# Reordering the attention prologue: uq and ukv projections, sub-key transposes and the first two head steps on the tensor, scalar and vector engines

A Trainium2 kernel in raw Bass, reviewed for correctness before it was run.

## The reference

~~~python
import math
import jax, jax.numpy as jnp
from jax import lax
import numpy as np
D_MODEL = 1024
BATCH = 1
SEQ = 256
DEPTH = 2
N_META = 16
EPS = 1e-6
MASK_VALUE = -1e30
SWA_HEADS = 8
SWA_KV_HEADS = 2
SWA_HEAD_DIM = 64
SWA_WINDOW = 128
SWA_BLOCK = 128
MLA_HEADS = 8
MLA_Q_LORA = 384
MLA_KV_LORA = 256
MLA_NOPE_DIM = 64
MLA_ROPE_DIM = 32
MLA_V_DIM = 64
MLA_QUERY_BLOCK = 128
ROPE_THETA = 10000.0
ATTN_ALIGN = 128
ATTN_SPLITS = (SWA_HEADS * SWA_HEAD_DIM, SWA_KV_HEADS * SWA_HEAD_DIM, SWA_KV_HEADS * SWA_HEAD_DIM,
               MLA_Q_LORA, MLA_KV_LORA, MLA_ROPE_DIM)
ATTN_IN = sum(ATTN_SPLITS)
ATTN_MIX = SWA_HEADS * SWA_HEAD_DIM + MLA_HEADS * MLA_V_DIM
GLA_HEADS = 4
GLA_KEY_DIM = D_MODEL // 2
GLA_VALUE_DIM = D_MODEL
GLA_HEAD_K = GLA_KEY_DIM // GLA_HEADS
GLA_HEAD_V = GLA_VALUE_DIM // GLA_HEADS
GLA_GATE_RANK = 16
GLA_GATE_TAU = 16.0
GLA_CHUNK = 64
GLA_SPLITS = (GLA_KEY_DIM, GLA_KEY_DIM, GLA_VALUE_DIM, GLA_VALUE_DIM, GLA_GATE_RANK)
GLA_IN = sum(GLA_SPLITS)
PEER_N_KEYS = 128
PEER_EXPERTS = PEER_N_KEYS ** 2
PEER_HEADS = 8
PEER_TOPK = 16
PEER_KEY_DIM = 128
PEER_TOKEN_BLOCK = 256
N_ATTN_LAYERS = (DEPTH + 1) // 2
N_GLA_LAYERS = DEPTH // 2
kernel_name = "hybrid_swa_mla_gla_peer_meta"
def rmsnorm(x, g):
    xf = x.astype(jnp.float32)
    y = xf * lax.rsqrt(jnp.mean(xf * xf, axis=-1, keepdims=True) + EPS)
    return (y * g.astype(jnp.float32)).astype(x.dtype)
def split_cols(t, sizes):
    idx = [int(v) for v in np.cumsum(sizes)[:-1]]
    return jnp.split(t, idx, axis=-1)
def rope_tables(n, offset):
    pos = (jnp.arange(n) - offset).astype(jnp.float32)
    inv = ROPE_THETA ** (-jnp.arange(0, MLA_ROPE_DIM, 2, dtype=jnp.float32) / MLA_ROPE_DIM)
    ang = pos[:, None] * inv[None, :]
    return jnp.cos(ang), jnp.sin(ang)
def apply_rope(x, cos, sin):
    xf = x.astype(jnp.float32)
    x1, x2 = jnp.split(xf, 2, axis=-1)
    return jnp.concatenate([x1 * cos - x2 * sin, x2 * cos + x1 * sin], axis=-1).astype(x.dtype)
def swa_sink_attention(q, k, v, sinks, valid):
    B, Lp, Hq, d = q.shape
    nb = Lp // SWA_BLOCK
    G = Hq // SWA_KV_HEADS
    qb = q.reshape(B, nb, SWA_BLOCK, SWA_KV_HEADS, G, d)
    def with_prev(t):
        tb = t.reshape(t.shape[0], nb, SWA_BLOCK, *t.shape[2:])
        prev = jnp.concatenate([jnp.zeros_like(tb[:, :1]), tb[:, :-1]], axis=1)
        return jnp.concatenate([prev, tb], axis=2)
    kb = with_prev(k)
    vb = with_prev(v)
    validb = with_prev(valid[None])[0]
    q_idx = jnp.arange(SWA_BLOCK) + SWA_BLOCK
    k_idx = jnp.arange(2 * SWA_BLOCK)
    diff = q_idx[:, None] - k_idx[None, :]
    band = (diff >= 0) & (diff < SWA_WINDOW)
    mask = band[None] & validb[:, None, :]
    s = jnp.einsum('bnqhgd,bnkhd->bnhgqk', qb, kb).astype(jnp.float32) * (d ** -0.5)
    s = jnp.where(mask[None, :, None, None], s, MASK_VALUE)
    sink = jnp.broadcast_to(sinks.reshape(SWA_KV_HEADS, G).astype(jnp.float32)[None, None, :, :, None, None],
                            s.shape[:-1] + (1,))
    p = jax.nn.softmax(jnp.concatenate([s, sink], axis=-1), axis=-1)[..., :-1]
    o = jnp.einsum('bnhgqk,bnkhd->bnqhgd', p.astype(v.dtype), vb)
    return o.reshape(B, Lp, Hq * d)
def mla_attention(q_nope, q_rope, k_nope, k_rope, v, valid):
    B, Lp, H, _ = q_nope.shape
    nb = Lp // MLA_QUERY_BLOCK
    scale = (MLA_NOPE_DIM + MLA_ROPE_DIM) ** -0.5
    k_idx = jnp.arange(Lp)
    def block(i):
        start = i * MLA_QUERY_BLOCK
        qn = lax.dynamic_slice_in_dim(q_nope, start, MLA_QUERY_BLOCK, axis=1)
        qr = lax.dynamic_slice_in_dim(q_rope, start, MLA_QUERY_BLOCK, axis=1)
        s = (jnp.einsum('bqhd,bkhd->bhqk', qn, k_nope)
             + jnp.einsum('bqhd,bkd->bhqk', qr, k_rope)).astype(jnp.float32) * scale
        q_idx = start + jnp.arange(MLA_QUERY_BLOCK)
        mask = (k_idx[None, :] <= q_idx[:, None]) & valid[None, :]
        s = jnp.where(mask, s, MASK_VALUE)
        p = jax.nn.softmax(s, axis=-1).astype(v.dtype)
        return jnp.einsum('bhqk,bkhd->bqhd', p, v)
    o = lax.map(block, jnp.arange(nb))
    return jnp.transpose(o, (1, 0, 2, 3, 4)).reshape(B, Lp, H * MLA_V_DIM)
def attn_mixer(h, w_in, q_norm, w_uq, kv_norm, w_ukv, sinks, w_out):
    B, L, D = h.shape
    pad = (-L) % ATTN_ALIGN
    Lp = L + pad
    proj = jnp.pad(h @ w_in, ((0, 0), (pad, 0), (0, 0)))
    qa, ka, va, cq, ckv, kr = split_cols(proj, ATTN_SPLITS)
    valid = jnp.arange(Lp) >= pad
    o_a = swa_sink_attention(qa.reshape(B, Lp, SWA_HEADS, SWA_HEAD_DIM),
                             ka.reshape(B, Lp, SWA_KV_HEADS, SWA_HEAD_DIM),
                             va.reshape(B, Lp, SWA_KV_HEADS, SWA_HEAD_DIM), sinks, valid)
    qh = (rmsnorm(cq, q_norm) @ w_uq).reshape(B, Lp, MLA_HEADS, MLA_NOPE_DIM + MLA_ROPE_DIM)
    q_nope, q_rope = qh[..., :MLA_NOPE_DIM], qh[..., MLA_NOPE_DIM:]
    kvh = (rmsnorm(ckv, kv_norm) @ w_ukv).reshape(B, Lp, MLA_HEADS, MLA_NOPE_DIM + MLA_V_DIM)
    k_nope, v_b = kvh[..., :MLA_NOPE_DIM], kvh[..., MLA_NOPE_DIM:]
    cos, sin = rope_tables(Lp, pad)
    q_rope = apply_rope(q_rope, cos[:, None, :], sin[:, None, :])
    k_rope = apply_rope(kr, cos, sin)
    o_b = mla_attention(q_nope, q_rope, k_nope, k_rope, v_b, valid)
    o = jnp.concatenate([o_a, o_b], axis=-1)[:, pad:]
    return o @ w_out
def gla_mixer(h, w_in, w_gate, b_gate, out_norm, w_out):
    B, L, D = h.shape
    C = GLA_CHUNK
    pad = (-L) % C
    Lp = L + pad
    nc = Lp // C
    proj = jnp.pad(h @ w_in, ((0, 0), (pad, 0), (0, 0)))
    q, k, v, r, g1 = split_cols(proj, GLA_SPLITS)
    valid = (jnp.arange(Lp) >= pad).astype(jnp.float32)[None, :, None]
    log_a = jax.nn.log_sigmoid((g1 @ w_gate + b_gate).astype(jnp.float32)) / GLA_GATE_TAU
    qf = (q.astype(jnp.float32) * GLA_HEAD_K ** -0.5).reshape(B, nc, C, GLA_HEADS, GLA_HEAD_K)
    kf = (k.astype(jnp.float32) * valid).reshape(B, nc, C, GLA_HEADS, GLA_HEAD_K)
    vf = (v.astype(jnp.float32) * valid).reshape(B, nc, C, GLA_HEADS, GLA_HEAD_V)
    bcum = jnp.cumsum(log_a.reshape(B, nc, C, GLA_HEADS, GLA_HEAD_K), axis=2)
    q_dec = qf * jnp.exp(bcum)
    k_dec = kf * jnp.exp(-bcum)
    k_end = kf * jnp.exp(bcum[:, :, -1:] - bcum)
    chunk_decay = jnp.exp(bcum[:, :, -1])
    tri = jnp.tril(jnp.ones((C, C), dtype=bool))
    a = jnp.einsum('bnqhd,bnkhd->bnhqk', q_dec, k_dec)
    a = jnp.where(tri, a, 0.0)
    o_intra = jnp.einsum('bnhqk,bnkhe->bnqhe', a, vf)
    def step(state, inp):
        qd, ke, vc, dec = inp
        o = jnp.einsum('bqhd,bhde->bqhe', qd, state)
        state = dec[..., None] * state + jnp.einsum('bkhd,bkhe->bhde', ke, vc)
        return state, o
    state0 = jnp.zeros((B, GLA_HEADS, GLA_HEAD_K, GLA_HEAD_V), jnp.float32)
    xs = (jnp.moveaxis(q_dec, 1, 0), jnp.moveaxis(k_end, 1, 0),
          jnp.moveaxis(vf, 1, 0), jnp.moveaxis(chunk_decay, 1, 0))
    _, o_inter = lax.scan(step, state0, xs)
    o = (o_intra + jnp.moveaxis(o_inter, 0, 1)).reshape(B, Lp, GLA_HEADS, GLA_HEAD_V)
    o = rmsnorm(o, out_norm)
    rg = jax.nn.silu(r.astype(jnp.float32)).reshape(B, Lp, GLA_HEADS, GLA_HEAD_V)
    o = (o * rg).reshape(B, Lp, GLA_VALUE_DIM)[:, pad:].astype(h.dtype)
    return o @ w_out
def peer_ffn(h, w_query, sub_keys, expert_u, expert_v):
    B, L, D = h.shape
    T = B * L
    tb = PEER_TOKEN_BLOCK
    n_blocks = -(-T // tb)
    flat = jnp.pad(h.reshape(T, D), ((0, n_blocks * tb - T), (0, 0))).reshape(n_blocks, tb, D)
    k = PEER_TOPK
    def block(xb):
        q = (xb @ w_query).reshape(tb, PEER_HEADS, 2, PEER_KEY_DIM // 2)
        s = jnp.einsum('thpd,pnd->thpn', q, sub_keys).astype(jnp.float32)
        top_s, top_i = lax.top_k(s, k)
        cand_s = top_s[:, :, 0, :, None] + top_s[:, :, 1, None, :]
        cand_i = top_i[:, :, 0, :, None] * PEER_N_KEYS + top_i[:, :, 1, None, :]
        best_s, best_j = lax.top_k(cand_s.reshape(tb, PEER_HEADS, k * k), k)
        idx = jnp.take_along_axis(cand_i.reshape(tb, PEER_HEADS, k * k), best_j, axis=-1)
        gate = jax.nn.softmax(best_s, axis=-1)
        u = expert_u[idx]
        act = jax.nn.gelu(jnp.einsum('thkd,td->thk', u, xb).astype(jnp.float32))
        w = (gate * act).astype(xb.dtype)
        return jnp.einsum('thk,thkd->td', w, expert_v[idx])
    out = lax.map(block, flat).reshape(n_blocks * tb, D)[:T]
    return out.reshape(B, L, D)
def setup_inputs(seed: int = 0) -> dict:
    key = jax.random.key(seed)
    ks = jax.random.split(key, 22)
    def nrm(i, shape, scale):
        return jax.random.normal(ks[i], shape, jnp.float32) * scale
    NA, NG = N_ATTN_LAYERS, N_GLA_LAYERS
    return {
        "x": nrm(0, (BATCH, SEQ, D_MODEL), 1.0),
        "meta_tokens": nrm(1, (N_META, D_MODEL), 1.0),
        "attn_norm": 1.0 + nrm(2, (NA, D_MODEL), 0.02),
        "attn_w_in": nrm(3, (NA, D_MODEL, ATTN_IN), D_MODEL ** -0.5),
        "mla_q_norm": 1.0 + nrm(4, (NA, MLA_Q_LORA), 0.02),
        "mla_w_uq": nrm(5, (NA, MLA_Q_LORA, MLA_HEADS * (MLA_NOPE_DIM + MLA_ROPE_DIM)), MLA_Q_LORA ** -0.5),
        "mla_kv_norm": 1.0 + nrm(6, (NA, MLA_KV_LORA), 0.02),
        "mla_w_ukv": nrm(7, (NA, MLA_KV_LORA, MLA_HEADS * (MLA_NOPE_DIM + MLA_V_DIM)), MLA_KV_LORA ** -0.5),
        "swa_sinks": nrm(8, (NA, SWA_HEADS), 0.5),
        "attn_w_out": nrm(9, (NA, ATTN_MIX, D_MODEL), ATTN_MIX ** -0.5),
        "gla_norm": 1.0 + nrm(10, (NG, D_MODEL), 0.02),
        "gla_w_in": nrm(11, (NG, D_MODEL, GLA_IN), D_MODEL ** -0.5),
        "gla_w_gate": nrm(12, (NG, GLA_GATE_RANK, GLA_KEY_DIM), GLA_GATE_RANK ** -0.5),
        "gla_b_gate": nrm(13, (NG, GLA_KEY_DIM), 0.1),
        "gla_out_norm": 1.0 + nrm(14, (NG, GLA_HEAD_V), 0.02),
        "gla_w_out": nrm(15, (NG, GLA_VALUE_DIM, D_MODEL), GLA_VALUE_DIM ** -0.5),
        "ffn_norm": 1.0 + nrm(16, (DEPTH, D_MODEL), 0.02),
        "peer_w_query": nrm(17, (DEPTH, D_MODEL, PEER_HEADS * PEER_KEY_DIM), D_MODEL ** -0.5),
        "peer_sub_keys": nrm(18, (DEPTH, 2, PEER_N_KEYS, PEER_KEY_DIM // 2), (PEER_KEY_DIM // 2) ** -0.5),
        "peer_u": nrm(19, (DEPTH, PEER_EXPERTS, D_MODEL), D_MODEL ** -0.5),
        "peer_v": nrm(20, (DEPTH, PEER_EXPERTS, D_MODEL), (PEER_HEADS * PEER_TOPK) ** -0.5),
        "final_norm": 1.0 + nrm(21, (D_MODEL,), 0.02),
    }
def reference(x, meta_tokens, attn_norm, attn_w_in, mla_q_norm, mla_w_uq, mla_kv_norm, mla_w_ukv,
              swa_sinks, attn_w_out, gla_norm, gla_w_in, gla_w_gate, gla_b_gate, gla_out_norm, gla_w_out,
              ffn_norm, peer_w_query, peer_sub_keys, peer_u, peer_v, final_norm):
    B = x.shape[0]
    meta = jnp.broadcast_to(meta_tokens.astype(x.dtype)[None], (B, N_META, x.shape[-1]))
    h = jnp.concatenate([meta, x], axis=1)
    for layer in range(DEPTH):
        i = layer // 2
        if layer % 2 == 0:
            h = h + attn_mixer(rmsnorm(h, attn_norm[i]), attn_w_in[i], mla_q_norm[i], mla_w_uq[i],
                               mla_kv_norm[i], mla_w_ukv[i], swa_sinks[i], attn_w_out[i])
        else:
            h = h + gla_mixer(rmsnorm(h, gla_norm[i]), gla_w_in[i], gla_w_gate[i], gla_b_gate[i],
                              gla_out_norm[i], gla_w_out[i])
        h = h + peer_ffn(rmsnorm(h, ffn_norm[layer]), peer_w_query[layer], peer_sub_keys[layer],
                         peer_u[layer], peer_v[layer])
    return rmsnorm(h, final_norm)[:, N_META:]
_drawn_inputs = setup_inputs
def setup_inputs(seed=0):
    import zlib
    import numpy as np
    out = dict(_drawn_inputs(seed))
    spreads = {}
    factors = {'attn_norm': 5.688,
     'mla_q_norm': 8.0,
     'mla_kv_norm': 8.0,
     'swa_sinks': 64.0,
     'gla_norm': 2.686,
     'gla_out_norm': 19.144,
     'ffn_norm': 31.117,
     'final_norm': 7.555}
    for name, (base, spread) in spreads.items():
        noise = np.random.default_rng([zlib.crc32(name.encode()), seed]).standard_normal(out[name].shape)
        drawn = base * np.exp(spread * noise) if base else spread * noise
        out[name] = __import__('jax').numpy.asarray(drawn.astype(out[name].dtype))
    for name, factor in factors.items():
        out[name] = (out[name] * factor).astype(out[name].dtype)
    return out
~~~

## The kernel before

This version passed the check below.

Parts that the change does not touch are left out, as marked.

~~~python
import numpy as np
import concourse.bass as bass
from concourse import mybir
from contextlib import ExitStack
F32 = mybir.dt.float32
U32 = mybir.dt.uint32
ALU = mybir.AluOpType
ACT = mybir.ActivationFunctionType
AX = mybir.AxisListType.X
P = 128
D = 1024
KC = D // P
N_META, SEQ = 16, 256
NB = 3
ROWS = NB * P
PAD = ROWS - N_META - SEQ
LIVE = ROWS - PAD
EPS = 1e-6
NEG = -1e30
HEADS = 16
HALF = HEADS // 2
HD = 64
QD = 96
ROPE = 16
Q_LORA, KV_LORA = 384, 256
WINDOW = 128
GH, GK, GV = 4, 128, 256
GKD, GVD, RANK = GH * GK, GH * GV, 16
TAU = 16.0
CHUNK = 64
TOPK, N_KEYS, PH = 16, 128, 8
EXPERTS = N_KEYS * N_KEYS
TT = P // PH
RING = 8
GELU_C = 0.7978845608028654
FIRST_TILE = PAD // TT
WSLOTS = 2
CONST_PARTS = [("ident", P), ("row_token", P), ("token", 8), ("place", 112 + P), ("iota", 16), ("tri", P), ("after", P),
               ("chunks", 2), ("neghalf", 8), ("cos", NB * ROPE), ("sin", NB * ROPE), ("mask_swa", 432), ("mask_mla", 432)]
CONST_AT = {}
# ... lines 41 to 44 left out
CONST_COLS = _at
LIVE_CONSTS = CONST_AT["cos"][0]
SCORE_AT = {2: (0, 272), 0: (272, 16), 1: (288, 144)}
SCORES = 432
LIVE_AT = (0, N_META, N_META + P)
# ... lines 50 to 77 left out
class Steps:
    def __init__(self, eng, sem):
        self.eng, self.sem, self.n = eng, sem, 0
    def did(self, ins):
        ins.then_inc(self.sem, 1)
        self.n += 1
# ... lines 84 to 112 left out
UNITS = (
# ... lines 114 to 119 left out
UNIT_AT = {u: n for n, u in enumerate(UNITS)}
assert len(UNIT_AT) == len(UNITS)
WEIGHTS = [("in_mid", ("mid", 2)), ("in_low", ("low", 2)), ("in_qa", ("qa", 2)), ("uq", ("uq", 2, 1)), ("ukv", ("ukv", 2, 1)),
           ("attn_out0", ("ao", 2, 0)), ("attn_out1", ("ao", 2, 1))]
WEIGHTS += gla_weights(1, [0]) + gla_weights(2, [])
GROUP_AT = {g: n for n, (g, _) in enumerate(WEIGHTS)}
UNIT_BANKS = (5, 6, 7)
def build(nc, io):
    ctx = ExitStack()
    with ctx:
        def sb(name, shape, dt=F32):
            return ctx.enter_context(nc.sbuf_tensor(name, shape, dt))
        def sem(name):
            return ctx.enter_context(nc.semaphore(name))
# ... lines 134 to 146 left out
        onorm = sb("onorm", [P, GV])
        def part(t, at, *shape):
            n = int(np.prod(shape))
            ap = t[:, at:at + n]
# ... lines 151 to 158 left out
        bank = ctx.enter_context(nc.psum_tensor("bank", [P, 8 * 512], F32))
# ... lines 160 to 305 left out
        def at_least(eng, semaphore, n):
            if not (isinstance(n, int) and n <= 0):
                eng.wait_ge(semaphore, n)
        def pipeline(eng, head_step):
            head_step(0, 0, 0, (0, 1, 2))
            for latent in range(2):
# ... lines 312 to 318 left out
        KEY_BLOCKS = [(2, 1), (2, 2), (1, 1)]
        def live_parts(b):
            return P if b else N_META
        def unit_bank(u):
            return UNIT_BANKS[UNIT_AT[u] % 3]
        def wait_filled(eng, u):
            n = UNIT_AT[u]
            eng.wait_ge(filled[n % 3], n // 3 + 1)
        def wait_emptied(eng, u):
            n = UNIT_AT[u]
            eng.wait_ge(emptied[n % 3], n // 3 + 1)
        def is_emptied(ins, u):
            ins.then_inc(emptied[UNIT_AT[u] % 3], 1)
        PASSES = {1: [0, 1], 2: [2]}
# ... lines 333 to 339 left out
        NORMS = [(0, b) for b in range(3)] + [(1, b) for b in range(3)] + [(2, 0), (2, 1), (3, 1), (4, 2), (5, 2), (6, 1), (6, 2)]
# ... lines 341 to 343 left out
        def _(sp):
            sp.dma_start(h[PAD:P, 0, :], io["meta_tokens"]).then_inc(x_in, 16)
            sp.dma_start(h[:, 1:3, :], io["x"].rearrange("a (b p) d -> p (a b) d", p=P)).then_inc(x_in, 16)
            def load_gain(n):
# ... lines 348 to 372 left out
            sp.dma_start(acon, io["consts"][:, LIVE_CONSTS:CONST_COLS]).then_inc(small_in, 16)
            sp.dma_start(low_gain[:, 0:Q_LORA], io["mla_q_norm"].broadcast_to([P, Q_LORA])).then_inc(small_in, 16)
            sp.dma_start(low_gain[:, Q_LORA:], io["mla_kv_norm"].broadcast_to([P, KV_LORA])).then_inc(small_in, 16)
            sp.dma_start(sink[:, 0:HALF], io["swa_sinks"].broadcast_to([P, HALF])).then_inc(small_in, 16)
            for layer in range(2):
                sp.dma_start(cand[:, P * layer:P * layer + P].rearrange("n (s d) -> n s d", s=2),
                             io["peer_sub_keys"][layer].rearrange("s n d -> n s d")).then_inc(small_in, 16)
            load_group(1)
            sp.dma_start(g1w[:, :, :], io["gla_w_in"][0, :, 3072:3088].rearrange("(k p) n -> p k n", p=P)).then_inc(small_in, 16)
# ... lines 382 to 406 left out
        def _(pool):
# ... lines 408 to 427 left out
            root(small[:, 0:1], small[:, 3:4], 1)
            def gathers(g, par, layer, side=None, side_at=("v", 11)):
                pool.wait_ge(idx_ready, g + 1)
                pool.sem_inc(go["pool"], 1)
# ... lines 432 to 434 left out
                for kind, table, rows, used, landed in (("u", io["peer_u"], urow, u_used, u_in), ("v", io["peer_v"], vrow, v_used, v_in)):
                    for k in range(TOPK):
# ... lines 437 to 441 left out
                        if side and (kind, k) == side_at:
                            side()
            def gathers_pairs(g0, n, layer):
                with pool.Fori(0, n) as j:
                    for i in range(2):
# ... lines 447 to 463 left out
        def _(pe):
# ... lines 465 to 474 left out
            def transposes(u, sources, width=P, parts=P):
                b = begin(u)
                for i, src in enumerate(sources):
                    last = nc.tensor.transpose(bank[0:width, b * 512 + i * parts:b * 512 + (i + 1) * parts], src, ident[0:parts, 0:parts])
                end(last, u)
            def weights(name):
                n = GROUP_AT[name]
                pe.wait_ge(w_in[n % WSLOTS], 16 * (n // WSLOTS + 1))
                return wring[:, n % WSLOTS, :]
            def project(u, w, lhs, n_k, width, parts=P):
                b = begin(u)
                for k in range(n_k):
                    last = nc.tensor.matmul(bank[0:parts, b * 512:b * 512 + width], lhs(k), w(k), start=(k == 0), stop=(k == n_k - 1))
                end(last, u)
            def rows_T(b):
                return lambda k: hT[:, k, b * P:b * P + P]
            def live_T(b, first=0):
                return lambda k: hT[:, first + k, max(b * P, PAD):b * P + P]
            def tr_stream(name, n, b, src=None):
                src = src or (lambda c: hn[:, b, c * P:c * P + P])
                if n is not None:
                    wait_normed(pe, n, b)
                for half in range(2):
                    transposes((name, b, half), [src(4 * half + i) for i in range(4)])
            def group_cols(w, width):
                v = part(w, 0, KC, width)
                return lambda k: v[:, k, :]
            pe.wait_ge(con_in, 16)
            for b in range(NB):
                tr_stream("tr_attn", 0, b)
            for name, u, width in (("in_mid", "mid", 512), ("in_low", "low", 416), ("in_qa", "qa", 512)):
                w = weights(name)
                for b in range(NB):
                    if name == "in_mid":
                        for half in range(2):
                            wait_emptied(pe, ("tr_attn", b, half))
                    project((u, b), group_cols(w, width), live_T(b), KC, width, live_parts(b))
            pe.wait_ge(low_ready, 1)
            for b in range(NB):
                for half, cs in enumerate((range(0, 4), range(4, 5))):
                    n = live_parts(b)
                    transposes(("tr_low", b, half), [low[0:n, b, c * P:c * P + P] for c in cs], parts=n)
            w = part(weights("uq"), 0, Q_LORA // P, HALF * QD)
            for b in range(NB):
                for half in range(2):
                    wait_emptied(pe, ("tr_low", b, half))
                for half in range(2):
                    project(("uq", b, half), lambda k: w[:, k, 384 * half:384 * half + 384], live_T(b), 3, 384,
                            live_parts(b))
            def transpose_qk(hh, par):
                pe.wait_ge(staged, 2 * hh + 2)
                at_least(pe, qT_ready, hh)
                at_least(pe, kT_ready, hh)
                pe.sem_inc(go["pe"], 1)
                for i, st in enumerate((q_stage, k_stage)):
                    for b in range(NB):
                        n, a = live_parts(b), i * 512 + LIVE_AT[b]
                        last = nc.tensor.transpose(bank[0:QD, a:a + n], st[0:n, par, b, :], ident[0:n, 0:n])
                last.then_inc(transposed, 1)
            def head_scores(hh, par):
                pe.wait_ge(qT_ready, hh + 1)
                pe.wait_ge(kT_ready, hh + 1)
                at_least(pe, masked, NB * hh)
                pe.sem_inc(go["pe"], 1)
                for b in (2, 0, 1):
                    a, w = SCORE_AT[b]
                    last = nc.tensor.matmul(bk(2, a, a + w), qT_head[0:QD, par, LIVE_AT[b]:LIVE_AT[b] + P],
                                            kT_head[0:QD, par, 0:w], start=True, stop=True)
                last.then_inc(scored, 1)
            def transpose_probs(hh, par):
# ... lines 545 to 551 left out
                for b in range(NB):
                    a = SCORE_AT[b][0]
                    last = nc.tensor.transpose(bank[0:N_META, 2560 + b * P:2560 + b * P + P], prob[:, par, a:a + N_META], ident)
                last.then_inc(p_transposed, 1)
            def head_values(hh):
                pe.wait_ge(pt_low, hh + 2)
                pe.wait_ge(pt_high, hh + 2)
                pe.wait_ge(o_taken, hh + 1)
                pe.sem_inc(go["pe"], 1)
                for b in range(NB):
                    for kb in range(b + 1):
                        n = live_parts(kb)
                        at = KEY_BLOCKS.index((b, kb)) if kb else b
                        last = nc.tensor.matmul(bk(6, b * HD, b * HD + HD), probT[0:n, int(kb == 0), at * P:at * P + P],
                                                v_all[0:n, kb, hh, :], start=(kb == 0), stop=(kb == b))
                last.then_inc(pv_done, 1)
            def head_step(i, par, latent, live=range(-1, 3)):
                if 2 in live:
                    transpose_qk(i + 2, par)
                if 1 in live:
                    head_scores(i + 1, 1 - par)
                if -1 in live:
                    head_values(i - 1)
                if 0 in live:
                    transpose_probs(i, par)
            pe.wait_ge(heads_ready, 1)
            head_step(-2, 0, 0, (2,))
            w = part(weights("ukv"), 0, KV_LORA // P, D)
            for b in range(NB):
                for half in range(2):
                    project(("ukv", b, half), lambda k: w[:, k, 512 * half:512 * half + 512],
                            live_T(b, 3), 2, 512, live_parts(b))
            for layer in range(2):
                transposes(("sk", layer), [cand[:, layer * P:layer * P + P]])
            head_step(-1, 1, 0, (1, 2))
            pipeline(pe, head_step)
            pe.wait_ge(o_taken, HEADS + 1)
            for half in range(2):
                transposes(("tr_o", 0, half), [hn[0:N_META, 0, (4 * half + i) * P:(4 * half + i) * P + P] for i in range(4)],
                           parts=N_META)
            def out_project(b, i):
                project(("ao", b, i), group_cols(weights(f"attn_out{i}"), 512), rows_T(b), KC, 512)
            def expert_queries(b):
                tr_stream("tr_ffn0", 1, b)
                for i in range(2):
                    wait_emptied(pe, ("tr_ffn0", b, i))
                pe.wait_ge(wq0_in, 32)
                if b == 0:
                    for i in range(2):
                        u = begin(("pq0_rows", i))
                        for k in range(KC):
                            last = nc.tensor.matmul(bank[0:N_META, u * 512:u * 512 + 512], hT[:, k, PAD:P], wq0[:, i, k, :],
                                                    start=(k == 0), stop=(k == KC - 1))
                        end(last, ("pq0_rows", i))
                    for i in range(2):
                        wait_emptied(pe, ("pq0_rows", i))
# ... lines 608 to 613 left out
                for x in range(PH):
                    u = begin(("pq0", b, x))
                    for k in range(KC):
                        last = nc.tensor.matmul(bk(u, 0, P), wq0[:, x // 4, k, (x % 4) * P:(x % 4) * P + P],
                                                hT[:, k, b * P:b * P + P], start=(k == 0), stop=(k == KC - 1))
                    end(last, ("pq0", b, x))
            for half in range(2):
                wait_emptied(pe, ("tr_o", 0, half))
            out_project(0, 0)
            out_project(0, 1)
            for b in (1, 2):
                tr_stream("tr_o", None, b)
            expert_queries(0)
            def prepare(g, layer, b):
                pe.wait_ge(pick_ready, g + 1)
                pe.wait_ge(u_used, RING + TOPK * g)
                pe.sem_inc(go["pe"], 1)
                pe.wait_ge(qnow_ready, g + 1)
                pe.sem_inc(go["pe"], 1)
                nc.tensor.matmul(score, q_now[:, :], skT[:, layer, :], start=True, stop=True).then_inc(scores_ready, 1)
                for i in range(2):
                    last = nc.tensor.matmul(bk(i), pick_now[:, :], hn[:, b, 512 * i:512 * i + 512], start=True, stop=True)
# ... lines 636 to 755 left out
            for b in (1, 2):
                for half in range(2):
                    wait_emptied(pe, ("tr_o", b, half))
            out_project(1, 0)
            out_project(1, 1)
# ... lines 761 to 779 left out
            with pe.Fori(25, 32) as g:
                prepare(g + 1, 1, 2)
                mix(g)
            mix(32)
        @block.scalar
        def _(act):
            def copy_unit(u, dst, src=None, width=512, parts=P):
                b = unit_bank(u)
                wait_filled(act, u)
                is_emptied(nc.scalar.activation(dst, bank[0:parts, b * 512:b * 512 + width] if src is None else src(b),
                                                ACT.Copy), u)
            def take_T(name, b, chunks=((0, 4), (4, 8)), tokens=P):
                for half, (c0, c1) in enumerate(chunks):
                    n = c1 - c0
                    copy_unit((name, b, half), hT[:, c0:c1, b * P + P - tokens:b * P + P],
                              lambda u: bk(u, 0, n * tokens).rearrange("p (c n) -> p c n", c=n))
            act.sem_inc(pt_low, 1)
            for b in range(NB):
                take_T("tr_attn", b)
            for b in range(NB):
                take_T("tr_low", b, ((0, 4), (4, 5)), live_parts(b))
            act.wait_ge(sk_zero, 1)
            for layer in range(2):
                u = ("sk", layer)
                wait_filled(act, u)
                b = unit_bank(u)
                nc.scalar.activation(skT[0:64, layer, 0:P], bank[0:64, b * 512:b * 512 + P], ACT.Copy)
                is_emptied(nc.scalar.activation(skT[64:P, layer, P:2 * P], bank[64:P, b * 512:b * 512 + P], ACT.Copy), u)
            def take_qT(hh, par):
                act.wait_ge(transposed, hh + 3)
                nc.scalar.activation(qT_head[0:QD, par, :], bank[0:QD, 0:LIVE], ACT.Copy).then_inc(qT_ready, 1)
            def take_probT(hh):
                act.wait_ge(p_transposed, hh + 3)
                nc.scalar.activation(probT[:, 0], bk(4, 0, NB * P), ACT.Copy).then_inc(pt_low, 1)
            def exps(hh, par):
                act.wait_ge(nm_ready, hh + 1)
                act.sem_inc(go["act"], 1)
                nm = stat[:, par, 3:6]
                for b in range(NB):
                    a, w = SCORE_AT[b]
                    nc.scalar.activation(prob[:, par, a:a + w], prob[:, par, a:a + w], ACT.Exp, bias=nm[:, b:b + 1],
                                         accum_out=stat[:, par, 6 + b:7 + b])
                nc.scalar.activation(stat[:, par, 9:12], nm, ACT.Exp, bias=sink[:, bass.ds(hh, 1)]).then_inc(probs_ready, 1)
            def head_step(i, par, latent, live=range(-1, 3)):
                if 2 in live:
                    take_qT(i + 2, par)
                if 1 in live:
                    exps(i + 1, 1 - par)
                if 0 in live:
                    take_probT(i)
            head_step(-2, 0, 0, (2,))
            head_step(-1, 1, 0, (1, 2))
            pipeline(act, head_step)
            for b in range(NB):
                take_T("tr_o", b, tokens=live_parts(b))
            def take_queries(b):
                take_T("tr_ffn0", b)
                if b == 0:
                    for i in range(2):
                        copy_unit(("pq0_rows", i), q_rows[0:N_META, 512 * i:512 * i + 512], parts=N_META)
                    copy_unit(("pq0_T",), qT[:, 0:N_META * PH].rearrange("p (t h) -> p h t", h=PH),
                              lambda u: bk(u, 0, P).rearrange("p (h t) -> p h t", h=PH))
                    wait_emptied(act, ("pq0_T",))
                    return
                t0 = (b * P - PAD) * PH
                for x in range(PH):
                    copy_unit(("pq0", b, x), qT[:, t0:t0 + P * PH].rearrange("p (t h) -> p t h", h=PH)[:, :, x], width=P)
                wait_emptied(act, ("pq0", b, PH - 1))
            place_all = const("place")
            def prepare(g, tile):
                at_least(act, scores_ready, g)
                act.sem_inc(go["act"], 1)
                nc.scalar.activation(q_now[:, :], qT[:, bass.ds(P * tile, P)], ACT.Copy).then_inc(qnow_ready, 1)
            def gate_exps(g):
                act.wait_ge(best_ready, g + 1)
                nc.scalar.activation(gate_e[:, :], best[:, :], ACT.Exp, bias=z[:, 0:1], accum_out=z[:, 1:2]).then_inc(gate_exp, 1)
            def mix(g, j):
# ... lines 857 to 861 left out
                for k in range(TOPK):
                    nc.scalar.activation(wplace[:, k, :], place_all[:, bass.ds(112 - TT * j, P)], ACT.Copy,
                                         scale=wgt[:, k:k + 1]).then_inc(placed, 1)
            def gla(t, full):
                rest = PASSES[full][:-1]
                every = [full] + rest
                def take_g(u, dst, scale=1.0):
                    wait_filled(act, u)
                    is_emptied(nc.scalar.activation(dst, bk(unit_bank(u)), ACT.Copy, scale=scale), u)
                if t == 0:
                    for b in every:
# ... lines 873 to 961 left out
        def _(dve):
            v = nc.vector
            steps = Steps(dve, d_step)
            n_norm = [0]
            def unit_ap(u, a=0, b=512):
                wait_filled(dve, u)
                return bk(unit_bank(u), a, b)
# ... lines 969 to 978 left out
            def norm(n, blocks):
# ... lines 980 to 985 left out
                for b in blocks:
                    v.scalar_tensor_tensor(out=hn[:, b, :], in0=h[:, b, :], scalar=small[:, 3 + b:4 + b], in1=gain[:, :],
                                           op0=ALU.mult, op1=ALU.mult).then_inc(hn_ready, 1)
            dve.sem_inc(pt_high, 1)
            dve.sem_inc(o_taken, 1)
            dve.sem_inc(u_used, RING)
            steps.did(v.memset(g1T[0:32, :, :], 1.0))
            steps.did(v.memset(h[0:PAD, 0, :], 0.0))
            v.memset(skT[:, :, :], 0.0).then_inc(sk_zero, 1)
            dve.wait_ge(x_in, 32)
            steps.settle()
            norm(0, range(NB))
            dve.wait_ge(rows_zero, 5)
            for b in range(NB):
# ... lines 1000 to 1002 left out
                for to, a in ((k_all, 0), (v_all, P)):
                    steps.did(v.tensor_copy(to[0:n, b, 0:HALF, 0:HD].rearrange("p (g r) d -> p g r d", g=2),
                                            src[0:n, a:a + P].rearrange("p (g d) -> p g d", g=2).unsqueeze(2)
                                            .broadcast_to([n, 2, 4, HD])))
                is_emptied(v.tensor_copy(low[0:n, b, 0:256], src[0:n, 256:512]), u)
            for b in range(NB):
                u = ("low", b)
                n = live_parts(b)
                is_emptied(v.tensor_copy(low[0:n, b, 256:672], unit_ap(u, 0, 416)[0:n]), u)
            dve.wait_ge(small_in, SMALL_LOADS * 16)
            steps.did(v.memset(sink[:, HALF:HEADS], NEG))
            for b in range(NB):
                wait_emptied(dve, ("mid", b))
                wait_emptied(dve, ("low", b))
                squares(low[:, b, 0:Q_LORA], rt[:, 0:Q_LORA], small[:, 6 + b:7 + b])
                steps.settle()
                squares(low[:, b, Q_LORA:Q_LORA + KV_LORA], rt[:, 0:KV_LORA], small[:, 9 + b:10 + b])
                steps.settle()
            mean(small[:, 6:9], Q_LORA)
            mean(small[:, 9:12], KV_LORA)
            roots()
            for b in range(NB):
                for a, w, s in ((0, Q_LORA, 12), (Q_LORA, KV_LORA, 15)):
                    ap = low[:, b, a:a + w]
                    steps.did(v.scalar_tensor_tensor(out=ap, in0=ap, scalar=small[:, s + b:s + b + 1], in1=low_gain[:, a:a + w],
                                                     op0=ALU.mult, op1=ALU.mult))
            steps.settle()
            dve.sem_inc(low_ready, 1)
            def rotate(x1, x2, t, shape, dst1, dst2, wide):
                cos, sin = (acst(n).rearrange("p (b r) -> p b r", b=NB) for n in ("cos", "sin"))
                if len(shape) == 4:
                    cos, sin = (a.unsqueeze(2).broadcast_to(shape) for a in (cos, sin))
                for i, (x, y) in enumerate(((x1, cos), (x2, sin), (x2, cos), (x1, sin))):
                    steps.did(v.tensor_tensor(t[i], x, y, ALU.mult))
                steps.settle()
                steps.did(v.tensor_tensor(dst1, wide(t[0]), wide(t[1]), ALU.subtract))
                steps.did(v.tensor_tensor(dst2, wide(t[2]), wide(t[3]), ALU.add))
                steps.settle()
            n = NB * ROPE
            t = [rt[:, i * n:(i + 1) * n].rearrange("p (b r) -> p b r", b=NB) for i in range(4)]
            rotate(low[:, :, 640:656], low[:, :, 656:672], t, [P, NB, ROPE], k_mla[:, :, :, 64:80], k_mla[:, :, :, 80:96],
                   lambda a: a.unsqueeze(2).broadcast_to([P, NB, HALF, ROPE]))
            for b in range(NB):
                u = ("qa", b)
                n = live_parts(b)
                is_emptied(v.tensor_scalar(q_swa[0:n, b], unit_ap(u)[0:n].rearrange("p (h d) -> p h d", h=HALF), HD ** -0.5, None,
                                           ALU.mult), u)
            for b in range(NB):
                wait_emptied(dve, ("qa", b))
            dve.sem_inc(heads_ready, 1)
            steps.did(v.memset(hT[:, :, 0:PAD], 0.0))
            for b in range(NB):
                for i in range(2):
                    u = ("uq", b, i)
                    n = live_parts(b)
                    is_emptied(v.tensor_scalar(q_mla[0:n, b, 4 * i:4 * i + 4, :].rearrange("p h d -> p (h d)"),
                                               unit_ap(u, 0, 384)[0:n], QD ** -0.5, None, ALU.mult), u)
            for b in range(NB):
                for i in range(2):
                    wait_emptied(dve, ("uq", b, i))
            def take_kT(hh, par):
                dve.wait_ge(transposed, hh + 3)
                v.tensor_copy(kT_head[0:QD, par, :], bank[0:QD, 512:512 + LIVE]).then_inc(kT_ready, 1)
            def mask_scores(hh, par, latent):
                dve.wait_ge(p_transposed, hh + 1)
                dve.wait_ge(scored, hh + 1)
                dve.sem_inc(go["dve"], 1)
                for b in range(NB):
                    a, w = SCORE_AT[b]
                    v.tensor_tensor_reduce(out=prob[:, par, a:a + w], in0=bk(2, a, a + w),
                                           in1=masks[:, latent * SCORES + a:latent * SCORES + a + w], scale=1.0, scalar=-3e38, op0=ALU.add,
                                           op1=ALU.max, accum_out=stat[:, par, b:b + 1]).then_inc(masked, 1)
                dve.wait_ge(masked, NB * hh + NB)
                v.tensor_scalar(stat[:, par, 3:6], stat[:, par, 0:3], sink[:, bass.ds(hh, 1)], -1.0, ALU.max, ALU.mult)\
                    .then_inc(nm_ready, 1)
            def denominators(hh, par):
                dve.wait_ge(probs_ready, hh + 1)
                at_least(dve, o_taken, hh)
                dve.sem_inc(go["dve"], 1)
                v.tensor_tensor(stat[:, par, 12:15], stat[:, par, 6:9], stat[:, par, 9:12], ALU.add).then_inc(den_ready, 1)
                dve.wait_ge(den_ready, 2 * hh + 1)
                v.reciprocal(stat[:, par, 12:15], stat[:, par, 12:15]).then_inc(den_ready, 1)
            def take_values(hh, par):
                dve.wait_ge(den_ready, 2 * hh + 2)
                dve.wait_ge(pv_done, hh + 1)
                dve.sem_inc(go["dve"], 1)
                v.tensor_tensor(hn[:, :, bass.ds(hh * HD, HD)], bk(6, 0, NB * HD).rearrange("p (b d) -> p b d", b=NB),
                                stat[:, par, 12:15].unsqueeze(2).broadcast_to([P, NB, HD]), ALU.mult).then_inc(o_taken, 1)
            def take_probT(hh):
                dve.wait_ge(p_transposed, hh + 3)
                v.tensor_copy(probT[0:N_META, 1], bank[0:N_META, 2560:2560 + NB * P]).then_inc(pt_high, 1)
            def head_step(i, par, latent, live=range(-1, 3)):
                if 2 in live:
                    take_kT(i + 2, par)
                if 1 in live:
                    mask_scores(i + 1, 1 - par, latent)
                if 0 in live:
                    denominators(i, par)
                if -1 in live:
                    take_values(i - 1, 1 - par)
                if 0 in live:
                    take_probT(i)
            head_step(-2, 0, 0, (2,))
            n = NB * HALF * ROPE
            t = [rt[:, i * n:(i + 1) * n].rearrange("p (b h r) -> p b h r", b=NB, h=HALF) for i in range(4)]
            rotate(q_mla[:, :, :, 64:80], q_mla[:, :, :, 80:96], t, [P, NB, HALF, ROPE], q_mla[:, :, :, 64:80],
                   q_mla[:, :, :, 80:96], lambda a: a)
            for b in range(NB):
                for i in range(2):
                    u = ("ukv", b, i)
                    n = live_parts(b)
                    src = unit_ap(u)[0:n].rearrange("p (h d) -> p h d", h=4)
                    steps.did(v.tensor_copy(k_mla[0:n, b, 4 * i:4 * i + 4, 0:HD], src[:, :, 0:HD]))
                    is_emptied(v.tensor_copy(v_all[0:n, b, HALF + 4 * i:HALF + 4 * i + 4, :], src[:, :, HD:2 * HD]), u)
            for b in range(NB):
                for i in range(2):
                    wait_emptied(dve, ("ukv", b, i))
            dve.sem_inc(heads_ready, 1)
            head_step(-1, 1, 0, (1, 2))
            pipeline(dve, head_step)
            def add_to_h(u, b, i):
                hs = h[:, b, 512 * i:512 * i + 512]
                is_emptied(v.tensor_tensor(hs, hs, unit_ap(u), ALU.add), u)
            for i in range(2):
                add_to_h(("ao", 0, i), 0, i)
            for i in range(2):
                wait_emptied(dve, ("ao", 0, i))
            norm(1, [0])
            def ready_for_queries(b):
                for i in range(2):
                    add_to_h(("ao", b, i), b, i)
                for i in range(2):
                    wait_emptied(dve, ("ao", b, i))
                norm(1, [b])
            def best16(vals, rest_ap, values, indices, topk):
                topk.chain(v.max(values[:, 0:8], vals))
                topk.did(v.max_index(indices[:, 0:8], values[:, 0:8], vals))
                topk.chain(v.match_replace(rest_ap, values[:, 0:8], vals, -3e38))
                topk.chain(v.max(values[:, 8:16], rest_ap))
                topk.chain(v.max_index(indices[:, 8:16], values[:, 8:16], rest_ap))
            topk = Steps(dve, topk_step)
            mixs = Steps(dve, mix_step)
            def choose(g, layer):
                dve.wait_ge(scores_ready, g + 1)
                at_least(dve, idx_taken, g)
# ... lines 1148 to 1150 left out
                for s in range(2):
                    best16(score[:, s * P:s * P + P], rest[:, s, :], top[:, s, :], top_i[:, s, :], topk)
                topk.did(v.tensor_copy(top_f[:, :, :], top_i[:, :, :]))
                pair = cand[:, :].rearrange("p (a b) -> p a b", a=TOPK)
                topk.chain(v.tensor_tensor(pair, top[:, 0, :].unsqueeze(2).broadcast_to([P, TOPK, TOPK]),
                                           top[:, 1, :].unsqueeze(1).broadcast_to([P, TOPK, TOPK]), ALU.add))
                best16(cand[:, :], cand_rest[:, :], best, best_j, topk)
                topk.did(v.tensor_scalar(digit[:, 0, :], best_j[:, :], 4, None, ALU.logical_shift_right))
                topk.did(v.tensor_scalar(digit[:, 1, :], best_j[:, :], 15, None, ALU.bitwise_and))
                topk.chain(v.tensor_scalar(z[:, 0:1], best[:, 0:1], -1.0, None, ALU.mult))
                dve.sem_inc(best_ready, 1)
                topk.chain(v.tensor_copy(digit_f[:, :, :], digit[:, :, :]))
                topk.chain(v.tensor_tensor(onehot[:, :, :], digit_f[:, :, :].rearrange("p s k -> p (s k)").unsqueeze(2).broadcast_to([P, 2 * TOPK, TOPK]),
                                           const("iota").unsqueeze(1).broadcast_to([P, 2 * TOPK, TOPK]), ALU.is_equal))
                one = onehot[:, :, :].rearrange("p (s k) a -> p s k a", s=2)
                topk.chain(v.tensor_tensor(one, one, top_f[:, :, :].unsqueeze(2).broadcast_to([P, 2, TOPK, TOPK]), ALU.mult))
                topk.chain(v.tensor_reduce(out=picked[:, :, :].rearrange("p s k -> p (s k)"), in_=onehot[:, :, :], axis=AX, op=ALU.add))
                topk.chain(v.tensor_scalar(picked[:, 0, :], picked[:, 0, :], float(N_KEYS), float(layer * EXPERTS), ALU.mult, ALU.add))
# ... lines 1169 to 1174 left out
            def dot(g, slots):
                dve.wait_ge(xrep_ready, g + 1)
                dve.sem_inc(go["dve"], 1)
                for k in slots:
                    dve.wait_ge(u_in[k % RING], 16 * (2 * g + k // RING + 1))
                    v.tensor_tensor_reduce(out=urow[:, k % RING, :], in0=urow[:, k % RING, :], in1=xrep, scale=1.0, scalar=0.0,
                                           op0=ALU.mult, op1=ALU.add, accum_out=dots[:, k:k + 1]).then_inc(u_used, 1)
            def weigh(g):
                dve.wait_ge(u_used, RING + TOPK * (g + 1))
# ... lines 1184 to 1204 left out
            FIRST, SECOND = range(0, TOPK // 2), range(TOPK // 2, TOPK)
            def tile(g, b, layer, j, side=None):
                pick(g + 1, j)
                dot(g, SECOND)
# ... lines 1209 to 1214 left out
            def gla(t, full):
# ... lines 1216 to 1219 left out
                elif t == 1:
                    for b in every:
# ... lines 1222 to 1227 left out
                        wait_emptied(dve, u)
                        v.scalar_tensor_tensor(out=e, in0=l, scalar=TAU, in1=e, op0=ALU.mult, op1=ALU.subtract).then_inc(minus_abs, 1)
                    for b in every:
                        l, e = la[:, place_of(b, full), :], ex[:, place_of(b, full), :]
                        dve.wait_ge(gate_log, nth_gate(b))
                        v.scalar_tensor_tensor(out=l, in0=e, scalar=-1.0 / TAU, in1=l, op0=ALU.mult, op1=ALU.add).then_inc(decay_ready, 1)
                elif t == 2:
                    wait_emptied(dve, ("decay", full))
                    wait_emptied(dve, ("gq", full))
                    steps.chain(v.tensor_tensor(gq, gq, qdT, ALU.mult))
                    v.tensor_tensor(kd, gk[:, 0, :], kdT, ALU.mult).then_inc(kd_ready, 1)
                    dve.wait_ge(kd_ready, full)
                    for b in every:
                        k = gk[:, place_of(b, full), :]
                        wait_emptied(dve, ("gk", b))
                        v.tensor_tensor(k, k, ex[:, place_of(b, full), :], ALU.mult).then_inc(kend_ready, 1)
                elif t == 3:
                    u = ("att", full)
# ... lines 1246 to 1256 left out
                elif t == 5:
# ... lines 1258 to 1276 left out
                    steps.settle()
                    v.tensor_tensor(og, og, gr, ALU.mult).then_inc(og_ready, 1)
                elif t == 6:
                    for i in range(2):
# ... lines 1281 to 1284 left out
            def next_state(u, out, before, x, c):
# ... lines 1286 to 1288 left out
                if x % 2:
                    is_emptied(ins, u)
            wait_emptied(dve, ("sk", 0))
            wait_emptied(dve, ("sk", 1))
            pick(0, 7)
            choose(0, 0)
# ... lines 1295 to 1312 left out
SMALL_LOADS = 10
_INS = ["x", "meta_tokens", "attn_norm", "attn_w_in", "mla_q_norm", "mla_w_uq", "mla_kv_norm", "mla_w_ukv", "swa_sinks",
        "attn_w_out", "gla_norm", "gla_w_in", "gla_w_gate", "gla_b_gate", "gla_out_norm", "gla_w_out", "ffn_norm",
        "peer_w_query", "peer_sub_keys", "peer_u", "peer_v", "final_norm"]
def kernel(**inputs):
# ... lines 1318 to 1323 left out
    io = {n: nc.dram_tensor(n, a.shape, mybir.dt.from_np(a.dtype), kind="ExternalInput").ap() for n, a in arrays.items()}
    io["out"] = nc.dram_tensor("out", (1, SEQ, D), F32, kind="ExternalOutput").ap()
# ... lines 1326 to 1329 left out
~~~

## The change

The sliding-window heads need only the `qa` and `mid` projections, so their first two pipeline steps can start before the MLA projections. The change issues the first head step ahead of the `uq` projection and the second ahead of `ukv`. The projections then fill the gaps while the scalar and vector engines evacuate transposes, mask scores and take exponentials. The scalar engine's copies of the transposed sub-keys move behind its first two head steps to follow the new tensor order.

~~~diff
--- before.py
+++ after.py
@@ -513,15 +513,8 @@
             for b in range(NB):
                 for half, cs in enumerate((range(0, 4), range(4, 5))):
                     n = live_parts(b)
                     transposes(("tr_low", b, half), [low[0:n, b, c * P:c * P + P] for c in cs], parts=n)
-            w = part(weights("uq"), 0, Q_LORA // P, HALF * QD)
-            for b in range(NB):
-                for half in range(2):
-                    wait_emptied(pe, ("tr_low", b, half))
-                for half in range(2):
-                    project(("uq", b, half), lambda k: w[:, k, 384 * half:384 * half + 384], live_T(b), 3, 384,
-                            live_parts(b))
             def transpose_qk(hh, par):
                 pe.wait_ge(staged, 2 * hh + 2)
                 at_least(pe, qT_ready, hh)
                 at_least(pe, kT_ready, hh)
@@ -575,16 +568,23 @@
                 if 0 in live:
                     transpose_probs(i, par)
             pe.wait_ge(heads_ready, 1)
             head_step(-2, 0, 0, (2,))
+            w = part(weights("uq"), 0, Q_LORA // P, HALF * QD)
+            for b in range(NB):
+                for half in range(2):
+                    wait_emptied(pe, ("tr_low", b, half))
+                for half in range(2):
+                    project(("uq", b, half), lambda k: w[:, k, 384 * half:384 * half + 384], live_T(b), 3, 384,
+                            live_parts(b))
+            head_step(-1, 1, 0, (1, 2))
             w = part(weights("ukv"), 0, KV_LORA // P, D)
             for b in range(NB):
                 for half in range(2):
                     project(("ukv", b, half), lambda k: w[:, k, 512 * half:512 * half + 512],
                             live_T(b, 3), 2, 512, live_parts(b))
             for layer in range(2):
                 transposes(("sk", layer), [cand[:, layer * P:layer * P + P]])
-            head_step(-1, 1, 0, (1, 2))
             pipeline(pe, head_step)
             pe.wait_ge(o_taken, HEADS + 1)
             for half in range(2):
                 transposes(("tr_o", 0, half), [hn[0:N_META, 0, (4 * half + i) * P:(4 * half + i) * P + P] for i in range(4)],
@@ -797,15 +797,8 @@
             for b in range(NB):
                 take_T("tr_attn", b)
             for b in range(NB):
                 take_T("tr_low", b, ((0, 4), (4, 5)), live_parts(b))
-            act.wait_ge(sk_zero, 1)
-            for layer in range(2):
-                u = ("sk", layer)
-                wait_filled(act, u)
-                b = unit_bank(u)
-                nc.scalar.activation(skT[0:64, layer, 0:P], bank[0:64, b * 512:b * 512 + P], ACT.Copy)
-                is_emptied(nc.scalar.activation(skT[64:P, layer, P:2 * P], bank[64:P, b * 512:b * 512 + P], ACT.Copy), u)
             def take_qT(hh, par):
                 act.wait_ge(transposed, hh + 3)
                 nc.scalar.activation(qT_head[0:QD, par, :], bank[0:QD, 0:LIVE], ACT.Copy).then_inc(qT_ready, 1)
             def take_probT(hh):
@@ -828,8 +821,15 @@
                 if 0 in live:
                     take_probT(i)
             head_step(-2, 0, 0, (2,))
             head_step(-1, 1, 0, (1, 2))
+            act.wait_ge(sk_zero, 1)
+            for layer in range(2):
+                u = ("sk", layer)
+                wait_filled(act, u)
+                b = unit_bank(u)
+                nc.scalar.activation(skT[0:64, layer, 0:P], bank[0:64, b * 512:b * 512 + P], ACT.Copy)
+                is_emptied(nc.scalar.activation(skT[64:P, layer, P:2 * P], bank[64:P, b * 512:b * 512 + P], ACT.Copy), u)
             pipeline(act, head_step)
             for b in range(NB):
                 take_T("tr_o", b, tokens=live_parts(b))
             def take_queries(b):
@@ -1049,18 +1049,8 @@
                                            ALU.mult), u)
             for b in range(NB):
                 wait_emptied(dve, ("qa", b))
             dve.sem_inc(heads_ready, 1)
-            steps.did(v.memset(hT[:, :, 0:PAD], 0.0))
-            for b in range(NB):
-                for i in range(2):
-                    u = ("uq", b, i)
-                    n = live_parts(b)
-                    is_emptied(v.tensor_scalar(q_mla[0:n, b, 4 * i:4 * i + 4, :].rearrange("p h d -> p (h d)"),
-                                               unit_ap(u, 0, 384)[0:n], QD ** -0.5, None, ALU.mult), u)
-            for b in range(NB):
-                for i in range(2):
-                    wait_emptied(dve, ("uq", b, i))
             def take_kT(hh, par):
                 dve.wait_ge(transposed, hh + 3)
                 v.tensor_copy(kT_head[0:QD, par, :], bank[0:QD, 512:512 + LIVE]).then_inc(kT_ready, 1)
             def mask_scores(hh, par, latent):
@@ -1102,8 +1092,19 @@
                     take_values(i - 1, 1 - par)
                 if 0 in live:
                     take_probT(i)
             head_step(-2, 0, 0, (2,))
+            steps.did(v.memset(hT[:, :, 0:PAD], 0.0))
+            for b in range(NB):
+                for i in range(2):
+                    u = ("uq", b, i)
+                    n = live_parts(b)
+                    is_emptied(v.tensor_scalar(q_mla[0:n, b, 4 * i:4 * i + 4, :].rearrange("p h d -> p (h d)"),
+                                               unit_ap(u, 0, 384)[0:n], QD ** -0.5, None, ALU.mult), u)
+            for b in range(NB):
+                for i in range(2):
+                    wait_emptied(dve, ("uq", b, i))
+            head_step(-1, 1, 0, (1, 2))
             n = NB * HALF * ROPE
             t = [rt[:, i * n:(i + 1) * n].rearrange("p (b h r) -> p b h r", b=NB, h=HALF) for i in range(4)]
             rotate(q_mla[:, :, :, 64:80], q_mla[:, :, :, 80:96], t, [P, NB, HALF, ROPE], q_mla[:, :, :, 64:80],
                    q_mla[:, :, :, 80:96], lambda a: a)
@@ -1117,9 +1118,8 @@
             for b in range(NB):
                 for i in range(2):
                     wait_emptied(dve, ("ukv", b, i))
             dve.sem_inc(heads_ready, 1)
-            head_step(-1, 1, 0, (1, 2))
             pipeline(dve, head_step)
             def add_to_h(u, b, i):
                 hs = h[:, b, 512 * i:512 * i + 512]
                 is_emptied(v.tensor_tensor(hs, hs, unit_ap(u), ALU.add), u)
~~~

## The check

The check is the build for the chip, then a run in the instruction-level simulator with its race detector on. The run must end, and the outputs must be finite and agree with the reference within bounds. The ways it can end:

A. it passes
B. a data race: two accesses to the same memory (SBUF, PSUM or DRAM) that nothing orders, a PSUM bank conflict among them
C. a semaphore race: a wait that different increments can meet, or an increment or clear that is not ordered with a wait and can change what the wait sees
D. deadlock or hang: instructions wait on each other for ever, whether the build finds the cycle, the simulator stops, or the run times out
E. NaN or inf turns up in an output or on the way
F. wrong values: finite, but they differ from the reference by more than the check allows
G. a read of memory that was never written or still holds another tile's data, or an access out of bounds
H. the build refuses the kernel: no space, an operand or instruction that the hardware rules do not allow, or a check of the builder such as low-precision accumulation
I. the chip stops the program with an error

## The review, before the run

**PSUM bank 5, sub-keys against probability transposes (highest risk).** `UNIT_BANKS = (5, 6, 7)` and a unit's bank is `UNIT_AT[u] % 3`. The `UNITS` table is not shown, but filled/emptied counting requires it to follow PE order. PE issues tr_attn 6, mid 3, low 3, qa 3, tr_low 6, uq 6 and ukv 6, which is 33 units. So `("sk", 0)` is unit 33 in bank 5 and `("sk", 1)` is unit 34 in bank 6.

`transpose_probs` writes `bank[0:N_META, 2560 + b * P:...]`, and 2560 / 512 is bank 5. Its b = 0 transpose covers partitions 0–15, columns 0–127. The ACT copy into `skT[0:64, layer, 0:P]` reads partitions 0–63 of the same columns. These are the same bytes.

Before the change, ACT copied both sub-key units and then ran `take_qT(0)`. PE's `transpose_qk(1)` waited `at_least(pe, qT_ready, hh)` with hh = 1, so every later PE write to bank 5 followed the sub-key read.

After the change, the ACT order is `take_qT(0)`, `take_qT(1)`, `exps(0)`, sub-key copies, pipeline. The PE order is sk transposes, then `head_step(0, 0, 0, (0, 1, 2))`:
- `transpose_qk(2)` needs qT_ready ≥ 2 and kT_ready ≥ 2. ACT's part is `take_qT(1)`, before the copies.
- `head_scores(1)` needs qT_ready ≥ 2, kT_ready ≥ 2 and masked ≥ 3. All precede the copies or come from DVE.
- `transpose_probs(0)` must wait for the probabilities, probs_ready ≥ 1. That comes from `exps(0)`, also before the copies. A pt_low/pt_high wait at hh = 0 would be met by the initial `act.sem_inc(pt_low, 1)` and `dve.sem_inc(pt_high, 1)`.

PE has no `wait_emptied(pe, ("sk", 0))` in the shown code. The next unit's `begin`, tr_o at unit 35, is beyond the head loop. PE may therefore overwrite or collide with bank 5 while ACT reads it. The Trainium skill's PSUM page says two engines on one bank and quadrant at once are not arbitrated by hardware. Timing probably favours ACT, since PE has six transposes and three score matmuls first, but that is not an order. This place deserves the least trust.

**Bank 6.** `head_values(0)` waits pt_low ≥ 2, produced by `take_probT(0)`, which follows both sub-key copies on ACT. Safe.

**Banks 0, 1, 2.** `transpose_qk(1)` waits qT_ready ≥ 1 and kT_ready ≥ 1 before reusing banks 0 and 1. `head_scores(0)` is the first use of bank 2. Interleaved uq/ukv units stay in banks 5–7. Safe.

**Unit counts.** The order uq, ukv, sk is unchanged on PE, and DVE still empties uq before ukv. Filled and emptied counts still match.

**Progress.** PE `transpose_qk(0)` releases `take_qT(0)` and `take_kT(0)`; DVE then empties uq. `transpose_qk(1)` and `head_scores(0)` release `mask_scores(0)` and `exps(0)`; DVE then rotates and empties ukv. Removing the sk wait from ACT's front is necessary, since sk is now filled after head step −1. The remaining doubt is the staging code, not shown: it must stage heads 0 and 1 after heads_ready 1 alone. Staging each half of the heads behind its own heads_ready value would satisfy this.

**hT.** `v.memset(hT[:, :, 0:PAD], 0.0)` moves later, but `live_T` starts at `max(b * P, PAD)`, so uq and ukv never read it. The rotation's `steps.settle()` still covers it. PE keeps its tr_low emptied waits before uq.

**q_mla, k_mla.** uq is emptied before the rotation, and the second `heads_ready` increment still follows rotation and ukv.

**Weights.** uq and ukv keep their group order and slots.

**prob and stat.** Head 0 now uses them before the `rt` scratch of the rotation. This is safe unless the two share storage, which the shown code does not suggest.

**Numerics and shapes.** No operand changes.

Chances: A 10%, B 76%, C 2%, D 6%, E 1%, F 3%, G 1%, H 0.5%, I 0.5%.

Forecast: B

## The result

The version failed with a data race.

~~~text
PsumBankConflict: PSUM bank conflict (core 0): Activation READ(bank) and the earlier PE WRITE(bank) both use PSUM bank 5, partitions 0-31, and nothing orders them: the earlier instruction is PE instruction #173 and engine Activation is only synchronized with PE instructions through #157. Two engines may not access one 2048-byte PSUM bank within the same 32-partition quadrant at the same time, reads included and whether or not their bytes overlap (here partitions 0-15 on PE and 0-63 on Activation): the bank is one single-ported RAM per partition and the hardware does not arbitrate. On trn2 the NEFF runs to completion and NRT reports TRAINIUM_NC_ERROR_TYPE_PSUM_COLLISION (NRT_EXEC_COMPLETED_WITH_ERR, code 1004), a colliding read can return corrupted data and a colliding Activation or DVE write is mostly dropped; measured for every pairing of a PE write, an Activation read or write and a DVE read or write in one block, clean across quadrants and across banks. Order the two with a semaphore wait, or put them on different banks. (neuron-cc's scheduler fences such pairs, in a pass concourse does not run; Tile serializes the accesses to each PSUM bank.)
Prior Instruction I-4808 :  PE Matmult out=[dt.float32@bank_set+2816:[[4096, 16], [1, 128]]] in=[dt.float32@con_set:[[786, 128], [1, 128]], dt.float32@arena_set+8288:[[18432, 128], [1, 16]]] start_tensor_calc=True stop_tensor_calc=True is_transpose=True tile_size=(128, 32) tile_position=(0, 0)  update:S[p_transposed]++1
Current Instruction I-8207 : ACT Activation wait:S[filled5]>=12 out=[dt.float32@skT_set:[[512, 64], [1, 128]]] in=[dt.float32@bank_set+2560:[[4096, 64], [1, 128]], 0, 1, 0] func=ActivationFunctionType.Copy 
~~~

## The repair

A later version passed the same check. Against the failing version:

~~~diff
--- before.py
+++ after.py
@@ -578,18 +578,20 @@
                             live_parts(b))
             head_step(-1, 1, 0, (1, 2))
             w = part(weights("ukv"), 0, KV_LORA // P, D)
             for b in range(NB):
                 for half in range(2):
                     project(("ukv", b, half), lambda k: w[:, k, 512 * half:512 * half + 512],
                             live_T(b, 3), 2, 512, live_parts(b))
             for layer in range(2):
                 transposes(("sk", layer), [cand[:, layer * P:layer * P + P]])
+            for u in (("ukv", NB - 1, 1), ("sk", 0), ("sk", 1)):
+                wait_emptied(pe, u)
             pipeline(pe, head_step)
             pe.wait_ge(o_taken, HEADS + 1)
             for half in range(2):
                 transposes(("tr_o", 0, half), [hn[0:N_META, 0, (4 * half + i) * P:(4 * half + i) * P + P] for i in range(4)],
                            parts=N_META)
             def out_project(b, i):
                 project(("ao", b, i), group_cols(weights(f"attn_out{i}"), 512), rows_T(b), KC, 512)
             def expert_queries(b):
                 tr_stream("tr_ffn0", 1, b)
~~~

## Why

**The fault.** The edit moved the scalar engine's sub-key copies from in front of `head_step(-2, 0, 0, (2,))` to behind `head_step(-1, 1, 0, (1, 2))`. Nothing on the tensor engine was given a wait in exchange. A later tensor-engine write to bank 5 therefore lost its ordering against the first of those copies.

**The bank.** The message's reader waits for `S[filled5]>=12`. `wait_filled` waits for `n // 3 + 1` on `filled[n % 3]`, so the unit is 33. Counting PE units gives the same number: 6 tr_attn, 9 mid/low/qa, 6 tr_low, 6 uq and 6 ukv make 33 units ahead of `("sk", 0)`. `UNIT_BANKS = (5, 6, 7)` puts it in bank 5. The reader's output `skT_set`, 64 partitions by 128 columns from offset 0, is the first copy of layer 0.

The writer's output starts at 2816 = 2560 + 2 * 128. That is the b = 2 transpose of `transpose_probs`, whose target starts at column 2560 = 5 * 512, also bank 5. Its columns 2816–2943 do not overlap the read's 2560–2687. The pair conflicts because both use bank 5 in the first quadrant. The b = 0 transpose writes 2560–2687 on partitions 0–15, which are bytes the copy does read.

**Why nothing orders them.** The conflicting write belongs to the pipeline's first call, `head_step(0, 0, 0, (0, 1, 2))`. In any later step that contains `head_values`, that function stands before `transpose_probs`. `head_values(0)` waits for `pt_low` 2, which `take_probT(0)` gives only after ACT's sub-key copies.

In the first call, the visible waits on ACT are for `qT_ready` of at most 2, which `take_qT(1)` gives before the copies. The probabilities come from `exps(0)`, also before the copies. The lines at the head of `transpose_probs` are left out, but the tool shows that they add no edge from the copy.

**Why the earlier version passed.** There ACT ran both copies before `take_qT(0)`. `transpose_qk(1)` waits `at_least(pe, qT_ready, hh)` with hh = 1. Every PE instruction after it, including the first `transpose_probs`, was thus behind the copies.

**The repair.** `wait_emptied(pe, ("sk", 0))` waits for `emptied[0]` ≥ 12. Its increment rides on the second ACT copy of layer 0, which follows the first copy in ACT's in-order queue. The pipeline's first bank 5 write now comes after the read. This is a cure, since it restores the missing order.

`("sk", 1)` is unit 34 in bank 6. The first shown head write there is `head_values(0)`, which `pt_low` ≥ 2 already puts behind the copies. `("ukv", NB - 1, 1)` is unit 32 in bank 7, which no shown head-pipeline line uses. The ukv wait, met by DVE, does not bear on the reported pair. The `("sk", 1)` wait is met only after all four copies in ACT's in-order queue, so it orders the reported pair too and is redundant beside the `("sk", 0)` wait.

The three waits were run only together. Keeping only the `("sk", 0)` wait is a smaller repair that the shown code supports (not run). The wait closes no cycle in the shown code: the copies need `sk_zero`, given early by DVE, the filled units, and the two head steps before them on ACT, none of which waits on the pipeline.

**Not settled.** The evidence does not show whether the copy actually returned probabilities in place of sub-keys in the simulator. It also does not show whether left-out lines gave a reason for the other two waits.

## On a chip

It would do harm on a chip whenever the two accesses meet: the Trainium skill's page "PSUM — Partial Sum Buffer" says the hardware does not arbitrate, reports `PSUM_COLLISION` with status 1004, and mostly gives colliding readers wrong data. By the code, even without a meeting in time, a b = 0 transpose that lands first would put probabilities into rows 0–15 of `skT` for layer 0. No chip run is shown.

## The review in hindsight

The forecast and the cause were right. The deciding step was to list the ACT and DVE waits on PE's path from the sub-key transposes to the first `transpose_probs`, the likely left-out ones included, and find that none needs the moved copies: those that ACT meets are met before the copies, and the others come from DVE. It also showed which old wait, `at_least(pe, qT_ready, hh)` with hh = 1, had carried the order before.

One aside is weak: "Timing probably favours ACT, since PE has six transposes and three score matmuls first". Their visible ACT and DVE waits (`qT_ready`, `kT_ready`, `masked`) do not include `exps(0)`, so as far as shown that work can run while ACT is still in the exponentials. `probs_ready` rises on the last instruction of `exps(0)`, immediately before ACT turns to the copies, so PE can be released just as they start. The tool listed the PE write as the earlier access. The review rightly did not rest its forecast on timing.

## What to carry to other kernels

When a block moves later on one engine, list what its old place ordered by accident: every semaphore increment that used to come after it and now comes before it. For each, find the other engine's waits on it and ask whether they still protect the memory that the moved block reads. Count PSUM by bank and quadrant, since the pair reported here shared no bytes, and where a reader loses its implied order, make the later writer wait explicitly for that reader's completion.
